# A change to a kernel

A Trainium2 kernel in raw Bass. Each change is traced through the code before it is run; then its result is given, and at the end why.

## The inputs

From the reference program:

~~~python
D_MODEL = 1024
BATCH = 1
SEQ = 256
DEPTH = 2
DEC_BATCH = 8
DEC_SEQ = 4
PAST_LEN = 1024
PAGE_SIZE = 128
N_EVEN = (DEPTH + 1) // 2
N_ODD = DEPTH // 2
EPS = 1e-6
D_A = D_MODEL // 2
CONV_A_WIDTH = 31
GDN_HEADS = 4
GDN_DK = 128
GDN_DV = 128
GDN_CONV = 4
GDN_CHUNK = 64
QKV_W = GDN_HEADS * (2 * GDN_DK + GDN_DV)
IN_AB = 2 * D_A + QKV_W + GDN_HEADS * GDN_DV + 2 * GDN_HEADS
C_PATTERNS = ((128, 1), (512, 4), (2048, 16))
N_GROUPS = len(C_PATTERNS)
C_HEADS = 8
C_HD = D_MODEL // C_HEADS
ROT_DIM = C_HD // 4
ROPE_THETA = 500000.0
ATT_BLOCK = 128
IN_C = 3 * N_GROUPS * C_HEADS * C_HD
PEER_HEADS = 8
N_KEYS = 128
N_EXPERTS = N_KEYS * N_KEYS
PEER_TOPK = 16
PEER_DKEY = 128
PEER_HALF = PEER_DKEY // 2
PEER_BLOCK = 128
PLE_DIM = 256
kernel_name = 'hybrid_conv_delta_dilated_peer_decode_step'
~~~

The reference program's inputs, by name, type and shape:

~~~text
x_prompt: float32 [1, 256, 1024]
x_sample: float32 [8, 4, 1024]
state_conv_a: float32 [1, 8, 30, 512]
state_conv_qkv: float32 [1, 8, 3, 1536]
state_delta: float32 [1, 8, 4, 128, 128]
cache_kv_w128: float32 [1, 8, 128, 2, 8, 128]
cache_kv_w512: float32 [1, 8, 512, 2, 8, 128]
cache_kv_w2048: float32 [1, 8, 1024, 2, 8, 128]
p_prompt: float32 [2, 1, 256, 256]
p_sample: float32 [2, 8, 4, 256]
norm_mix: float32 [2, 1024]
norm_ffn: float32 [2, 1024]
norm_ple: float32 [2, 1024]
norm_final: float32 [1024]
w_in_ab: float32 [1, 1024, 3080]
conv_a_w: float32 [1, 31, 512]
conv_a_b: float32 [1, 512]
ln_a_g: float32 [1, 512]
ln_a_b: float32 [1, 512]
conv_qkv_w: float32 [1, 4, 1536]
a_log: float32 [1, 4]
dt_bias: float32 [1, 4]
gdn_norm_g: float32 [1, 128]
w_out_ab: float32 [1, 1024, 1024]
w_in_c: float32 [1, 1024, 9216]
w_out_c: float32 [1, 1024, 1024]
peer_wq: float32 [2, 1024, 1024]
peer_keys: float32 [2, 8, 2, 128, 64]
peer_u: float32 [2, 16384, 1024]
peer_v: float32 [2, 16384, 1024]
ple_gate: float32 [2, 1024, 1024]
ple_proj: float32 [2, 256, 1024]
~~~

## The kernel

This version passes the check below. Parts that the changes do not touch are left out, as marked.

~~~python
from contextlib import ExitStack
from itertools import chain
import numpy as np
import concourse.bass as bass
from concourse import mybir
F32 = mybir.dt.float32
U32 = mybir.dt.uint32
ALU = mybir.AluOpType
ACT = mybir.ActivationFunctionType
AX_X = mybir.AxisListType.X
D = 1024
KC = D // 128
SEQ, DEC_B, DEC_T = 256, 8, 4
# ... lines 14 to 47 left out
class Phase:
# ... lines 49 to 56 left out
    def sb(self, name, shape, dt=F32):
        return self.ctx.enter_context(self.nc.sbuf_tensor(f"{self.name}_{name}", shape, dt))
    def ps(self, name, shape):
        return self.ctx.enter_context(self.nc.psum_tensor(f"{self.name}_{name}", shape, F32))
# ... lines 61 to 112 left out
def first_norm_phase(nc, K, T, hT, ahead):
    x, xs, h, hs, ident = K["x"], K["xs"], K["h"], K["hs"], K["ident"]
    with ExitStack() as ctx:
        P = Phase(nc, ctx, "n0")
        gain, gain_s, four = P.sb("gain", [128, D]), P.sb("gain_s", [128, 256]), P.sb("four", [128, 128])
        st = P.sb("st", [128, 3, 4])
        pt = [P.ps(f"pt{t}", [128, D]) for t in range(2)] + [P.ps("pt2", [128, 512])]
        p_sum = P.ps("p_sum", [128, 512])
# ... lines 121 to 125 left out
        with nc.Block() as block:
            @block.sync
            def _(sp):
# ... lines 129 to 134 left out
                sp.dma_start(gain[:], broadcast_rows(T["norm_mix"][0:1, :], D)).then_inc(gain_in, 16)
# ... lines 136 to 143 left out
            def _(dve):
# ... lines 145 to 154 left out
                ch.step(V.tensor_scalar(st[:, 0:2, 1:2], st[:, 0:2, 0:1], 1.0 / D, EPS, ALU.mult, ALU.add))
                dve.wait_ge(sum_ready, 1)
                ch(V.tensor_scalar(st[:, 2, 1:2], p_sum[:, 0:1], 1.0 / D, EPS, ALU.mult, ALU.add))
# ... lines 158 to 182 left out
            def _(act):
                act.wait_ge(x_in[1], 16)
                nc.scalar.activation(h[:, 1, :], x[:, 1, :], ACT.Square, accum_out=st[:, 1, 0:1]).then_inc(square_done, 1)
                act.wait_ge(mean_ready, 1)
                nc.scalar.activation(st[:, :, 2:3], st[:, :, 1:2], ACT.Sqrt).then_inc(root_ready, 1)
                act.wait_ge(cols_ready, 1)
                nc.scalar.activation(hT[:, :, 0:128], pt[0][:].rearrange("q (k c) -> q k c", k=KC), ACT.Copy)
                act.wait_ge(cols_ready, 3)
                for half in range(2):
                    nc.scalar.activation(hT[:].rearrange("p (j e) n -> p e j n", e=2)[:, half, :, SEQ:],
                                         pt[2][:, half * 128:half * 128 + 128].rearrange("p (j n) -> p j n", j=4),
# ... lines 194 to 200 stand in the diff
    FIRST_QKV, FIRST_OUT = 8, 20
    LEVELS = (6, 6, 2)
    UPDATE_AT = (4, 6, 6, 4)
    GATES, CROSS, CHAIN = 0, 10, 24
    level_key = lambda lev: 12 + 2 * lev
    class Lanes:
        def __init__(self, lanes):
            self.heads = [[next(lane), i, lane] for i, lane in enumerate(lanes)]
        def run(self, limit=None):
            while self.heads:
                first = min(self.heads, key=lambda e: e[:2])
                if limit is not None and first[0] >= limit:
                    return
                first[0] = next(first[2], None)
                if first[0] is None:
                    self.heads.remove(first)
    with ExitStack() as ctx:
        P = Phase(nc, ctx, "mix0")
# ... lines 219 to 232 left out
        ca = mixT[:, 0:4, :]
# ... lines 234 to 250 left out
        Lm = lambda t, lev: first_lm[:, t, lev] if lev < 2 else later_lm[:, t, lev - 2]
        windows = P.sb("windows", [128, DEC_B, DEC_T, CAW])
        R, R_s = P.sb("solved", [128, 2, 4, 2, 128]), P.sb("solved_s", [128, 2, 128])
        S0 = P.sb("S_sample", [128, DEC_B, 4, 128])
        kd, kd_s = P.sb("k_decay", [128, 2, 4, 128]), P.sb("k_decay_s", [128, 128])
        qe = P.sb("q_exp", [128, 2, 4, 128])
        qz, wz = P.sb("q_wide_s", [128, DEC_B, 4, 32]), P.sb("w_wide_s", [128, DEC_B, 4, 32])
        M = conv[:].rearrange("p c n -> p (c n)")[:, 0:1536].rearrange("p (m h n) -> p m h n", m=3, h=GH)
# ... lines 259 to 266 stand in the diff
        cross_of = [b.rearrange("q (h s c) -> q h s c", h=4, s=2) for b in bank]
        G = lambda k: cst[:, k * 128:k * 128 + 128]
        sum_to, sum_all, sum_to_s, sum_all_s = (G(k) for k in range(4))
        mask_s = [G(4), G(5)]
        C = lambda k: cst[:, 768 + k * CHUNK:832 + k * CHUNK]
        incl, mask, id64 = C(0), [C(1 + lev) for lev in range(6)], C(7)
        first_in, q_in, a_in, delta_in, state_in = (
            P.sem(n) for n in ("first_in", "q_in", "a_in", "delta_in", "state_in"))
# ... lines 275 to 283 left out
        sig_done, glu_done, gate_done, ca_ready, mean_ready, centred, spare_ready, var_ready, ln_args, ln_root, ya_ready, ya_done = (
            P.sem(n) for n in ("sig_done", "glu_done", "gate_done", "ca_ready", "mean_ready", "centred", "spare_ready",
                               "var_ready", "ln_args", "ln_root", "ya_ready", "ya_done"))
# ... lines 287 to 294 left out
        cleared, qz_done, wS_ready, vs_done, os_ready, os_copied, oT_ready, vm_done, s_update, s_added = (
            P.sem(n) for n in ("cleared", "qz_done", "wS_ready", "vs_done", "os_ready", "os_copied", "oT_ready",
                               "vm_done", "s_update", "s_added"))
# ... lines 298 to 303 left out
        acc_of = lambda j: bank[6 + j % 2][:, 0:NTOK]
        wpiece = wring[:].rearrange("p c k n -> p (c k n)").rearrange("p (s k n) -> p s k n", s=4, k=KC)
        spare = lambda c: (sig if c < 2 else sqs)[:, c % 2, :]
# ... lines 307 to 314 left out
        with nc.Block() as block:
            @block.sync
            def _(sp):
                late = list(rolls)
# ... lines 319 to 336 left out
                for s in range(4, 12):
                    sp.wait_ge(col_ready, 2 * (s - 3))
                    sp.dma_start(wpiece[:, s % 4], T["w_ab"][:, s]).then_inc(w_in[s % 4], 16)
# ... lines 340 to 347 left out
            def _(pe):
                mm = nc.tensor.matmul
                def column(j):
                    s = j // 2
                    if j % 2 == 0:
                        pe.wait_ge(w_in[s % 4], 16 * (s // 4 + 1))
# ... lines 354 to 365 left out
                def sums(i):
# ... lines 367 to 372 left out
                    mm(bank[0][0:8, 0:NTOK], win[:, 7 - m:15 - m], sqs[:, i % 2, :], start=(i == 0), stop=(i == 7)
                       ).then_inc(sum_step, 1)
                def widen(i):
# ... lines 376 to 379 left out
                    mm(bank[1 + i % 5][:, 0:NTOK], over(ident[0:8, m], 1, 128), rs[:], start=True, stop=True
                       ).then_inc(wide_ready, 1)
                def tile(t):
                    a, b, o = bank[2 * t], bank[2 * t + 1], TILES[t][0]
# ... lines 384 to 435 left out
                    yield CHAIN
                    pe.wait_ge(xx_done[t], 6)
                    pe.wait_ge(rv_done[t], 1)
                    for hd in range(GH):
                        for c in range(2):
                            r = half(c)
                            last = mm(bank[2 * t + hd // 2][r, hd % 2 * 256:hd % 2 * 256 + 256], XX[r, t, 0, hd, :],
                                      R[r, t, hd, :, :], start=True, stop=True)
                    last.then_inc(solved[t], 1)
                def samples():
                    a, b = bank[4], bank[5]
# ... lines 447 to 495 left out
                    nc.tensor.transpose(bank[6][:, 0:128], os_[:], ident[:]).then_inc(oT_ready, 1)
                    for hd in range(GH):
                        r = slice(32 * hd, 32 * hd + 32)
                        yield (23.2, CHAIN + 1.7, CHAIN + 5.5, CHAIN + 8.5)[hd]
# ... lines 500 to 504 left out
                        elif hd == 2:
                            pe.wait_ge(s_added, 2)
                        else:
                            pe.wait_ge(s_added, 3)
                            pe.wait_ge(m_done, 3)
                            pe.wait_ge(q_done, 2)
                        for hf in range(2):
                            last = mm(bank[UPDATE_AT[hd] + hf], kd_s[r, :], vm[r, hf * 4:hf * 4 + 4, :],
                                      start=True, stop=True)
                        last.then_inc(s_update, 1)
                def columns():
                    key = CROSS + 1.5
                    for j in (21, 22, 23):
                        steps = column(j)
                        yield key
                        if j == 22:
                            pe.wait_ge(tail_q_out, 1)
                        if j == 23:
                            pe.wait_ge(tail_q_out, 3)
                            pe.wait_ge(tail_a_out, 1)
                        for _ in range(KC):
                            yield key
                            next(steps)
                            key += 0.5
                        for _ in steps:
                            pass
                def branch():
                    yield 20.6
                    pe.wait_ge(gate_done, 3)
                    pe.wait_ge(ca_ready, 1)
                    for c in range(4):
                        last = mm(bank[6][:, 0:NTOK], ones[:], ca[:, c, :], start=(c == 0), stop=(c == 3))
                    last.then_inc(mean_ready, 1)
                    yield 21.6
                    pe.wait_ge(centred, 4)
                    for c in range(4):
                        pe.wait_ge(spare_ready, c + 1)
                        last = mm(bank[6][:, 0:NTOK], ones[:], spare(c), start=(c == 0), stop=(c == 3))
                    last.then_inc(var_ready, 1)
                def tails():
                    for part, key, at in ((0, 13.2, 6), (1, 16.4, 7), (2, 18.6, 7)):
                        yield key
                        if part == 0:
                            pe.wait_ge(last_q_ready, 2)
                            pe.wait_ge(gate_done, 1)
                        elif part == 1:
                            pe.wait_ge(gate_done, 2)
                        else:
                            pe.wait_ge(tail_a_out, 1)
                        for c in range(4):
                            last = nc.tensor.transpose(bank[at][0:27, c * 128:c * 128 + 128],
                                                       last_q[:, 4 * part + c, :], ident[:])
                        last.then_inc(tail_q_ready, 1)
                        if part == 1:
                            yield 17.6
                            pe.wait_ge(last_a_ready, 2)
                            pe.wait_ge(tail_q_out, 2)
                            for c in range(4):
                                last = nc.tensor.transpose(bank[7][0:62, c * 128:c * 128 + 128], last_a[:, c, :], ident[:])
                            last.then_inc(tail_a_ready, 1)
# ... lines 565 to 594 left out
                def main():
                    yield CHAIN + 1
# ... lines 597 to 602 left out
                    pe.wait_ge(s_added, 1)
# ... lines 604 to 606 left out
                    yield CHAIN + 2
# ... lines 608 to 612 left out
                    yield CHAIN + 3
# ... lines 614 to 617 left out
                    yield CHAIN + 4
# ... lines 619 to 626 left out
                    yield CHAIN + 5
# ... lines 628 to 631 left out
                    for part in range(2):
                        yield CHAIN + 6 + part
# ... lines 634 to 638 left out
                        for hd in range(GH):
                            last = mm(bank[0][0:8, cols], win[:, 7 - hd:15 - hd], sqr[:, hd, cols], start=(hd == 0),
                                      stop=(hd == GH - 1))
                        last.then_inc(osum_ready, 1)
                    yield CHAIN + 8
                    pe.wait_ge(m_done, 3)
                    carry(3, 2)
                    yield CHAIN + 9
                    pe.wait_ge(orecip_done, 1)
                    pe.wait_ge(og_done, 1)
                    for hd in range(GH):
                        last = mm(heads[1][:, hd, :], over(ident[0:8, hd], 1, 128), rs[:, 0:128], start=True, stop=True)
                    last.then_inc(owide_ready, 1)
                    yield CHAIN + 10
                    pe.wait_ge(orecip_done, 2)
                    pe.wait_ge(og_done, 2)
                    pe.wait_ge(state_out, 4)
                    for hd in range(GH):
# ... lines 657 to 662 stand in the diff
                for t, (o, p) in enumerate(TILES[0:2]):
                    for k in range(KC):
                        mm(bank[0][0:p, t * 8:t * 8 + 8], hT[:, k, o:o + p], wab[:, k, :], start=(k == 0), stop=(k == KC - 1))
                for k in range(KC):
                    for hd in range(GH):
# ... lines 668 to 674 stand in the diff
                lanes.run(CROSS)
                for j in range(6, 11):
                    whole(j)
                for j in range(11, 19):
                    whole(j)
                    sums(j - 11)
                whole(19)
                whole(20)
                for i in range(8):
                    widen(i)
                lanes.run()
            @block.scalar
            def _(act):
                ch = Chain(act, act_steps)
                A = nc.scalar.activation
                def take(i):
                    ci, acc = QC[i], acc_of(FIRST_QKV + i)
# ... lines 692 to 694 left out
                    ch.step(A(pq[:, ci, 3:], acc[:, 0:SEQ], ACT.Copy))
                    ch.settle()
                    A(sq[:, ci, :, 3:], acc[:, SEQ:].rearrange("p (b t) -> p b t", b=DEC_B), ACT.Copy
# ... lines 698 to 706 left out
                def exps(t):
# ... lines 708 to 713 left out
                    else:
                        A(eg_s[:], bank[5][:, 0:128], ACT.Exp)
# ... lines 716 to 721 left out
                def gate_out(c):
                    act.wait_ge(col_ready, FIRST_OUT + c + 1)
                    A(mixT[:, 4 + c, :], acc_of(FIRST_OUT + c), ACT.Silu).then_inc(gate_done, 1)
                def tile(t):
                    for lev in range(1, 6):
                        yield level_key(lev) + 0.5
                        act.wait_ge(p_ready[t], lev + 1)
                        A(P1[:, t], low[2 * t], ACT.Copy).then_inc(p_copied[t], 1)
                    yield CHAIN + 0.5
                    act.wait_ge(solved[t], 1)
                    A(R[:, t, 2:4], bank[2 * t + 1].rearrange("p (h s n) -> p h s n", h=2, s=2), ACT.Copy
                      ).then_inc(uw_done[t], 1)
# ... lines 734 to 740 left out
                def samples():
                    yield 23.35
                    act.wait_ge(oT_ready, 1)
                    A(sqr[:, :, SEQ:], bank[6][:, 0:128].rearrange("p (h n) -> p h n", h=GH), ACT.Square
                      ).then_inc(sqr_s_done, 1)
                def branch():
                    yield 21.2
                    for c in range(4):
                        act.wait_ge(centred, c + 1)
                        A(spare(c), ca[:, c, :], ACT.Square).then_inc(spare_ready, 1)
                    yield 22.2
                    act.wait_ge(ln_args, 1)
                    A(mean, mean, ACT.Sqrt).then_inc(ln_root, 1)
                    yield CHAIN + 2.7
                    act.wait_ge(ya_ready, 1)
                    for c in range(4):
                        A(ca[:, c, :], ca[:, c, :], ACT.Silu, scale=wa[:, c, 32:33], bias=wa[:, c, 33:34]).then_inc(ya_done, 1)
                    yield CHAIN + 4.7
                    A(gt[0:8, 0, 0:1], scale8[:], ACT.Sqrt)
                def tails():
                    yield 12.95
                    A(last_a[:, :, 0:30], pa[:, :, SEQ:SEQ + 30], ACT.Copy).then_inc(last_a_ready, 1)
                    A(last_a[:, :, 30:62].rearrange("p c (b t) -> p c b t", b=DEC_B),
                      sa[:, :, :, 30:34], ACT.Copy).then_inc(last_a_ready, 1)
                    for part, key, at in ((0, 13.7, 6), (1, 16.7, 7), (2, 19.1, 7)):
                        yield key
                        act.wait_ge(tail_q_ready, part + 1)
                        A(tail_q[:, part * 512:part * 512 + 512], bank[at][0:27, :], ACT.Copy).then_inc(tail_q_out, 1)
                        if part == 1:
                            yield 18.1
                            act.wait_ge(tail_a_ready, 1)
                            A(tail_a, bank[7][0:62, :], ACT.Copy).then_inc(tail_a_out, 1)
                def main():
                    for n, at in ((0, 0), (1, 2), (2, 0)):
                        yield CHAIN + 1.5 + n
                        act.wait_ge(state_ready, n + 1)
                        A(S[:, n], heads[at], ACT.Copy).then_inc(state_out, 1)
                    for part, at in ((0, 1), (1, 3)):
                        yield CHAIN + 4.5 + part
                        act.wait_ge(o_ready, part + 1)
                        A(sqr[:, :, part * 128:part * 128 + 128].rearrange("p h (c n) -> p c h n", c=2),
                          bank[at].rearrange("p (c h n) -> p c h n", c=2, h=GH), ACT.Square).then_inc(sqr_done, 1)
                    for part in range(2):
                        yield CHAIN + 7 + part
                        act.wait_ge(oargs_done, part + 1)
                        A(rs[:, PART[part]], rs[:, PART[part]], ACT.Sqrt).then_inc(oroot_done, 1)
                    yield CHAIN + 9
                    act.wait_ge(state_ready, 4)
                    A(S[:, 3], heads[2], ACT.Copy).then_inc(state_out, 1)
# ... lines 790 to 810 left out
                Lanes([tile(0), tile(1), main(), gates(), samples(), branch(), tails()]).run()
                act.wait_ge(ya_done, 4)
            @block.gpsimd
            def _(pool):
# ... lines 815 to 857 left out
                pool.dma_start(wring[:, 0], T["w_out0"][:, 0]).then_inc(w_out_in[0], 16)
                pool.wait_ge(col_ready, 24)
                pool.dma_start(wring[:, 1], T["w_out0"][:, 1]).then_inc(w_out_in[1], 16)
# ... lines 861 to 866 left out
                for h in range(GH):
                    pool.wait_ge(s_added, h + 1)
                    pool.dma_start(T["out_delta_s"][0][:, h].rearrange("b k v -> k b v"), S0[:, :, h, :]
                                   ).then_inc(states_stored, 16)
                pool.wait_ge(state_out, 4)
                pool.dma_start(T["out_delta_p"][0, 0].rearrange("h k v -> k h v"), S[:, 3]).then_inc(states_stored, 16)
            @block.vector
            def _(dve):
# ... lines 875 to 896 left out
                def glu(c):
                    dve.wait_ge(col_ready, 2 * c + 2)
                    dve.wait_ge(sig_done, c + 1)
                    acc, s = acc_of(2 * c + 1), sig[:, c % 2, :]
                    ch.step(TT(pa[:, c, 30:], acc[:, 0:SEQ], s[:, 0:SEQ], ALU.mult))
                    ch.step(TT(sa[:, c, :, 30:], acc[:, SEQ:].rearrange("p (b t) -> p b t", b=DEC_B),
# ... lines 903 to 934 left out
                def normalize(i):
                    dve.wait_ge(wide_ready, i + 1)
                    dve.wait_ge(silu_done, i + 1)
                    TT(conv[:, QC[i], :], conv[:, QC[i], :], bank[1 + i % 5][:, 0:NTOK], ALU.mult).then_inc(norm_done, 1)
                def tile(t):
                    o = TILES[t][0]
                    a, b = bank[2 * t], heads[2 * t + 1]
# ... lines 942 to 988 left out
                    yield CHAIN + 0.5
                    dve.wait_ge(solved[t], 1)
                    V.tensor_copy(R[:, t, 0:2], a.rearrange("p (h s n) -> p h s n", h=2, s=2)).then_inc(uw_done[t], 1)
                def samples():
                    a, b = bank[4], bank[5]
# ... lines 994 to 1044 left out
                    for h in range(GH):
                        if h == 1:
                            yield CHAIN + 0.9
# ... lines 1048 to 1052 left out
                            STT(out=og[:, :, SEQ:], in0=bank[6][:, 0:128].rearrange("p (h n) -> p h n", h=GH), scalar=gn[:, 0:1],
                                in1=mixT[:, 4:8, SEQ:], op0=ALU.mult, op1=ALU.mult).then_inc(og_s_done, 1)
                        yield (23.7, CHAIN + 4, CHAIN + 6.7, CHAIN + 11.7)[h]
# ... lines 1056 to 1060 left out
                        last.then_inc(s_added, 1)
                def branch():
                    key = level_key(0) + 0.6
                    yield key
                    for _ in convolve(11):
                        yield key
                    step = (20.3 - key) / len(taps)
                    while taps:
                        key += step
                        yield key
                        tap()
                    yield 20.4
                    ch.settle()
                    dve.wait_ge(samples_done, 4)
                    dve.sem_inc(ca_ready, 1)
                    yield 20.9
                    dve.wait_ge(mean_ready, 1)
                    for c in range(4):
                        STT(out=ca[:, c, :], in0=bank[6][:, 0:NTOK], scalar=-1.0 / D_A, in1=ca[:, c, :],
                            op0=ALU.mult, op1=ALU.add).then_inc(centred, 1)
                    yield 21.9
                    dve.wait_ge(var_ready, 1)
                    TS(mean, bank[6][:, 0:NTOK], 1.0 / D_A, EPS, ALU.mult, ALU.add).then_inc(ln_args, 1)
                    yield 22.55
                    dve.wait_ge(ln_root, 1)
                    ch(V.reciprocal(mean, mean))
                    yield CHAIN + 3.6
                    dve.wait_ge(centred, 4)
                    for c in range(4):
                        ch.step(TT(ca[:, c, :], ca[:, c, :], mean, ALU.mult))
                    ch.settle()
                    dve.sem_inc(ya_ready, 1)
# ... lines 1093 to 1099 left out
                def main():
                    yield CHAIN + 1
# ... lines 1102 to 1108 left out
                    yield CHAIN + 2.5
# ... lines 1110 to 1116 left out
                    yield CHAIN + 3.5
                    dve.wait_ge(q_ready, 2)
                    TT(qe[:, 1, :, half(0)], qe[:, 1, :, half(0)], low[4], ALU.subtract).then_inc(q_done, 1)
                    for part, at in ((0, 1), (1, 3)):
                        yield CHAIN + 4.6 + part
# ... lines 1122 to 1124 left out
                        for c in range(2):
                            cols = slice(part * 128 + c * CHUNK, part * 128 + (c + 1) * CHUNK)
                            last = STT(out=og[:, :, cols], in0=(low, high)[c][at], scalar=gn[:, 0:1],
                                       in1=mixT[:, 4:8, cols], op0=ALU.mult, op1=ALU.mult)
# ... lines 1129 to 1132 left out
                    for part in range(2):
                        yield CHAIN + 6.5 + part
                        dve.wait_ge(osum_ready, part + 1)
                        TS(rs[:, PART[part]], bank[0][0:8, PART[part]], 1.0 / GD, EPS, ALU.mult, ALU.add).then_inc(oargs_done, 1)
                    for part in range(2):
                        yield CHAIN + (7.4, 8.9)[part]
                        dve.wait_ge(oroot_done, part + 1)
                        V.reciprocal(rs[:, PART[part]], rs[:, PART[part]]).then_inc(orecip_done, 1)
                    for part in range(2):
                        yield CHAIN + 10.5 + part
                        dve.wait_ge(owide_ready, part + 1)
                        dve.wait_ge(og_done, part + 1)
                        if part:
                            dve.wait_ge(og_s_done, 1)
                            wide = banks[:, 0:2048].rearrange("p (a n) -> p a n", a=2)[:, :, 0:320].rearrange(
                                "p a (h n) -> p a h n", h=2)
                            pair = lambda ap: ap.rearrange("p (a h) n -> p a h n", a=2)
                            ch.step(TT(pair(mixT[:, 4:8, PART[1]]), pair(og[:, :, PART[1]]), wide, ALU.mult))
                        else:
                            ch.step(TT(mixT[:, 4:8, PART[0]], og[:, :, PART[0]], heads[1], ALU.mult))
# ... lines 1153 to 1158 left out
                for t in range(2):
                    ch.step(V.tensor_copy(ab[:, t, :], bank[0][:, t * 8:t * 8 + 8]))
                ch.step(V.tensor_copy(ab[:, 2, :].rearrange("p (a h) -> p a h", h=4)[:, :, 0], bank[0][:, 16:18]))
# ... lines 1162 to 1175 left out
                lanes = Lanes([tile(0), tile(1), samples(), main(), branch()])
                lanes.run(CROSS)
# ... lines 1178 to 1182 left out
                TS(rs[:], bank[0][0:8, 0:NTOK], 1.0, EPS, ALU.mult, ALU.add).then_inc(eps_done, 1)
# ... lines 1184 to 1192 left out
                lanes.run()
RING = 10
PAIR = 2 * TOPK
DIAGS = 4
PAIRS = [(g, hp) for g in (0, 1) for hp in range(PH // 2)] + [(2, 0)]
N_SLOTS = len(PAIRS) * PAIR
FIRST = (0, 4 * PAIR, 8 * PAIR)
LAST = (4 * PAIR - 1, 8 * PAIR - 1, N_SLOTS - 1)
QUERY_AT = {1: 4, 3: 5, 5: 6, 7: 7, **{12 + 8 * i: 8 + i for i in range(PH)}}
NORMS = [("ffn", 0), ("ffn", 2), ("ffn", 1), ("ple", 0), ("next", 0), ("ple", 1), ("next", 1), ("ple", 2), ("next", 2)]
# ... lines 1203 to 1209 stand in the diff
    group_of = lambda n: PAIRS[n // PAIR][0]
    at = {which: i for i, which in enumerate(NORMS)}
    turned = [which for which in NORMS if which[0] != "next" or not last_layer]
    turn_at = {which: i for i, which in enumerate(turned)}
    with ExitStack() as ctx:
        P = Phase(nc, ctx, f"tail{layer}")
        four, iota = P.sb("four", [128, 128]), P.sb("iota", [128, 16])
        qT, keysT = P.sb("qT", [128, PH, NTOK]), P.sb("keysT", [128, PH, NKEY])
# ... lines 1218 to 1228 left out
        st = P.sb("stats", [128, len(NORMS), 4])
        gain_a, gain_b, gain_s = P.sb("gain_a", [128, D]), P.sb("gain_b", [128, D]), P.sb("gain_s", [128, 3, 256])
        w_big = P.sb("w_big", [128, 2 * KC * 512])
        pT, sg = P.sb("pT", [128, 2, NTOK]), P.sb("gate_ple", [128, 2, 512])
        ring = P.sb("ring", [128, RING - 4, 2 * D])
        flat = wring[:].rearrange("p c k n -> p (c k n)")
        home = {6: 2, 7: 3, 8: 0, 9: 1}
        slot = lambda r: flat[:, home[r] * 2 * D:(home[r] + 1) * 2 * D] if r in home else ring[:, r, :]
# ... lines 1237 to 1243 stand in the diff
        w_gate_in = [P.sem(f"w_gate_in{c}") for c in range(2)]
        landed = [P.sem(f"landed{r}") for r in range(RING)]
        gain_in, gain_s_in, four_in, next_in, const_in, ple_in, w_emb_in, hs_in, stored = (
            P.sem(n) for n in ("gain_in", "gain_s_in", "four_in", "next_in", "const_in", "ple_in", "w_emb_in", "hs_in", "stored"))
        added, part_ready, sum_ready, mean_ready, root_ready, rows_ready, cols_ready, hT_ready = (
            P.sem(n) for n in ("added", "part_ready", "sum_ready", "mean_ready", "root_ready", "rows_ready",
                               "cols_ready", "hT_ready"))
        o_ready, q_ready, q_copied, score_ready, exp_ready, dot_ready, diag_ready, slot_done = (
            P.sem(n) for n in ("o_ready", "q_ready", "q_copied", "score_ready", "exp_ready", "dot_ready",
# ... lines 1253 to 1256 left out
        first_score = lambda i, c: (ps if i else acc[1])[:, c * 512:c * 512 + NKEY]
        queries = [(n, 0, 128) for n in range(PH)] + [(n, 128, NTOK) for n in range(PH)]
        gate_at = {(0, 0): 0, (0, 1): 1, (1, 0): 2, (1, 1): 3, (2, 0): 4}
        def gate_psum(g, c):
            if g == 2:
                return sp2[:, 0:256], acc[0][:, 512:768]
            return (sp2[:, 0:512], sp2[:, 512:1024]) if c == 0 else (acc[g][:, 0:512], acc[g][:, 512:1024])
        mark, exp_after = {}, {}
        with nc.Block() as block:
            @block.vector
            def _(dve):
# ... lines 1268 to 1279 left out
                def mean(kind, g):
# ... lines 1281 to 1284 left out
                    else:
                        dve.wait_ge(sum_ready, 1 + ("ffn", "ple", "next").index(kind))
                        src = ps[:, 0:1]
                    V.tensor_scalar(st[:, q, 1:2], src, 1.0 / D, EPS, ALU.mult, ALU.add).then_inc(mean_ready, 1)
# ... lines 1289 to 1306 left out
                def add_out(g, c):
                    if g < 2:
                        cols = slice(c * 512, (c + 1) * 512)
                        dve.wait_ge(o_ready, 1 + 3 * g + c)
                        ch.step(V.tensor_tensor(x[:, g, cols], x[:, g, cols], acc[g][:, cols], ALU.add))
                    else:
                        dve.wait_ge(o_ready, 3)
                        ch.step(V.tensor_tensor(xs[:], xs[:], sp2[:, 0:256], ALU.add))
                def add_experts(g):
                    dve.wait_ge(slot_done, LAST[g] + 1)
                    if g < 2:
                        ch.step(V.tensor_tensor(x[:, g, :], x[:, g, :], acc[g][:], ALU.add))
                    else:
                        ch.step(V.tensor_tensor(xs[:], xs[:], acc[0][:, 0:256], ALU.add))
# ... lines 1321 to 1328 left out
                def search(j):
                    s = lambda m: ps[:, score_at(m)]
# ... lines 1331 to 1471 left out
                def dot_product(n):
# ... lines 1473 to 1476 left out
                    u = slot(r)[:, 0:D]
# ... lines 1478 to 1546 left out
            def _(act):
# ... lines 1548 to 1553 left out
                def copy_columns(kind, g):
                    act.wait_ge(cols_ready, turn_at[kind, g] + 1)
                    if g < 2:
                        src = (acc[g] if kind == "ffn" else sp2)[:].rearrange("q (k c) -> q k c", k=KC)
                        A(hT[:, :, g * 128:g * 128 + 128], src, ACT.Copy).then_inc(hT_ready, 1)
                    else:
                        src = sp2[:, 512:768].rearrange("p (e j n) -> p e j n", e=2, j=4)
# ... lines 1561 to 1563 left out
                def copy_query(i):
                    n, lo, hi = queries[i]
                    act.wait_ge(q_ready, i + 1)
                    A(qT[:, n, lo:hi], sp2[:, i % 2 * 512:i % 2 * 512 + hi - lo], ACT.Copy).then_inc(q_copied, 1)
# ... lines 1568 to 1645 left out
            def _(pe):
                mm = nc.tensor.matmul
                def project_out(g, c):
                    if g == 2:
                        for k in range(KC):
                            for j in range(4):
                                last = mm(sp2[32 * j:32 * j + 32, 0:256], mixT[:, k, SEQ:NTOK],
                                          wring[:, j // 2, k, j % 2 * 256:j % 2 * 256 + 256],
                                          start=(k == 0), stop=(k == KC - 1))
# ... lines 1655 to 1661 stand in the diff
                def spread_sum(kind):
                    pe.wait_ge(part_ready, 1 + ("ffn", "ple", "next").index(kind))
                    mm(ps[:, 0:1], four[:], st[:, at[kind, 2], 0:1], start=True, stop=True).then_inc(sum_ready, 1)
                def turn(kind, g):
                    pe.wait_ge(rows_ready, at[kind, g] + 1)
                    if kind == "ffn":
                        dst = acc[g] if g < 2 else sp2
                        if g == 2:
                            pe.wait_ge(q_copied, 2)
                    else:
                        dst = sp2
# ... lines 1673 to 1685 left out
                def query(i):
# ... lines 1687 to 1691 left out
                    for k in range(KC):
                        last = mm(sp2[:, i % 2 * 512:i % 2 * 512 + hi - lo], w_query[:, n, k, :], hT[:, k, lo:hi],
# ... lines 1694 to 1705 left out
                def scores(j):
# ... lines 1707 to 1710 left out
                    for m in range(4):
                        r = slice(m % 2 * 64, m % 2 * 64 + 64)
                        for quad in range(1 if g < 2 else 4):
                            head = (hp if g < 2 else quad) * 2 + m // 2
                            q = slice(0, 128) if g < 2 else slice(quad * 32, quad * 32 + 32)
                            last = mm(ps[q, score_at(m)], qT[r, head, o:o + p], keysT[r, head, :],
                                      start=True, stop=True)
                    last.then_inc(score_ready, 1)
                def weighted_sum(n):
                    g = group_of(n)
                    v = slot(n % RING)[:, D:2 * D]
# ... lines 1722 to 1727 left out
                    if g < 2:
                        for c in range(2):
                            last = mm(acc[g][:, c * 512:(c + 1) * 512], diag[:, n % DIAGS, :],
                                      v[:, c * 512:(c + 1) * 512], start=first, stop=final)
                    else:
                        for j in range(4):
                            last = mm(acc[0][32 * j:32 * j + 32, 0:256], diag[:, n % DIAGS, 0:32],
# ... lines 1735 to 1813 left out
            def _(sp):
                if not w_out_there:
                    for c in range(2):
                        sp.dma_start(wring[:, c], T[f"w_out{layer}"][:, c]).then_inc(w_out_in[c], 16)
                sp.dma_start(gain_a[:], broadcast_rows(T["norm_ffn"][layer:layer + 1, :], D)).then_inc(gain_in, 16)
                sp.dma_start(w_query[:, 0:2], T[f"w_query{layer}"][:, 0:2]).then_inc(w_query_in[0], 16)
                sp.dma_start(four[:], T["c_four"]).then_inc(four_in, 16)
                sp.dma_start(gain_s[:], T["gain_s"][3 * layer + 1:3 * layer + 4].rearrange("a p n -> p a n")
                             ).then_inc(gain_s_in, 16)
                sp.dma_start(keysT[:], T[f"keysT{layer}"]).then_inc(const_in, 16)
                sp.dma_start(iota[:], T["c_iota"]).then_inc(const_in, 16)
                for c in range(1, 4):
                    sp.dma_start(w_query[:, 2 * c:2 * c + 2], T[f"w_query{layer}"][:, 2 * c:2 * c + 2]
                                 ).then_inc(w_query_in[c], 16)
                sp.dma_start(gain_b[:], broadcast_rows(T["norm_ple"][layer:layer + 1, :], D)).then_inc(ple_in, 16)
                sp.dma_start(pT[:], T[f"pT{layer}"]).then_inc(ple_in, 16)
                for to, frm, done in copies:
                    sp.dma_start(to, frm).then_inc(done, 16)
                sp.wait_ge(o_ready, 5)
                sp.dma_start(w_emb, T[f"w_emb{layer}"][:, 0]).then_inc(w_emb_in, 16)
# ... lines 1834 to 1840 left out
                sp.dma_start(gain_a[:], broadcast_rows(next_gain, D)).then_inc(next_in, 16)
                sp.wait_ge(q_ready, len(queries))
                for c in range(2):
                    sp.dma_start(w_gate[:, c], T[f"w_gate{layer}"][:, c]).then_inc(w_gate_in[c], 16)
# ... lines 1845 to 1853 left out
                for c, (to, frm, there) in enumerate(following):
# ... lines 1855 to 1858 left out
            def _(pool):
                if states_stored is not None:
                    pool.wait_ge(states_stored, 16 * (GH + 1))
# ... lines 1862 to 1883 left out
LATE = 6
HEAD = (4, 0)
# ... lines 1886 to 1889 left out
def dilated_phase(nc, K, T, wring, w_in, mixT, w_out_in, late_out):
    hT, h, ident = K["hT"], K["h"], K["ident"]
# ... lines 1892 to 1901 left out
    with ExitStack() as ctx:
        P = Phase(nc, ctx, "mix1")
# ... lines 1904 to 1917 left out
        acc = P.ps("acc", [128, 1024])
        turned, scores_p, units_p, wide = (P.ps("turned", [128, 512]), P.ps("scores_p", [128, 1024]),
                                           P.ps("units_p", [128, 512]), P.ps("wide", [128, 1024]))
# ... lines 1921 to 1933 left out
        acc_of = lambda n: acc[:, n % 2 * 512:n % 2 * 512 + 512]
        u_of = lambda half, n: 8 * half + n
        parts = lambda half, n: sum(1 + UNITS[i % 8][1] for i in range(u_of(half, n)))
        def scores_of(half, n):
            return acc if half and n % 2 else scores_p
# ... lines 1939 to 1950 left out
        with nc.Block() as block:
            @block.tensor
            def _(pe):
                mm = nc.tensor.matmul
                def job(n, side):
                    c, t = JOBS[n]
                    o, p = TILES[t]
                    w = wring[:, c % 2]
                    if t == 0:
                        pe.wait_ge(w_in[c % 2], 16 * (c // 2 + 1))
# ... lines 1961 to 2260 left out
            def _(act):
# ... lines 2262 to 2322 left out
                def sample_close(half):
# ... lines 2324 to 2329 left out
                    A(mixT[:, half * HH:half * HH + HH, SEQ:NTOK].rearrange("p j (b t) -> p b j t", b=DEC_B),
# ... lines 2331 to 2345 left out
                def take_out(half, n):
# ... lines 2347 to 2349 left out
                    A(mixT[:, half * HH + j, it * 128:it * 128 + 128], out_of(half, n), ACT.Copy).then_inc(out_done, 1)
# ... lines 2351 to 2407 left out
            def _(sp):
# ... lines 2409 to 2443 left out
                def copies(n):
# ... lines 2445 to 2447 left out
                copies(len(late) - sum(BESIDE.values()))
                for c in range(18):
# ... lines 2450 to 2452 left out
                    if c < 16:
                        sp.dma_start(wring[:, c % 2], T["w_qkv"][:, c + 2]).then_inc(w_in[c % 2], 16)
                    else:
                        sp.dma_start(wring[:, c % 2], T["w_out1"][:, c % 2]).then_inc(w_out_in[c % 2], 16)
                    if c == 17:
                        store(3 * c + 2)
                    copies(BESIDE.get(c, 0))
# ... lines 2460 to 2477 left out
OUTS = [("y_p", (1, SEQ, D)), ("y_s", (DEC_B, DEC_T, D)), ("conv_a_p", (1, 1, 30, D_A)),
# ... lines 2479 to 2483 left out
def build(nc, T):
    with ExitStack() as ctx:
        P = Phase(nc, ctx, "all", clears=False)
        K = {"x": P.sb("x", [128, 2, D]), "xs": P.sb("xs", [128, 256]), "ident": P.sb("ident", [128, 128]),
             "h": P.sb("h", [128, 3, D]), "hs": P.sb("hs", [128, 256]), "hT": P.sb("hT", [128, KC, NTOK]),
             "mixT": P.sb("mixT", [128, KC, NTOK])}
        x, xs, h, hT, mixT = K["x"], K["xs"], K["h"], K["hT"], K["mixT"]
        cache_out, late_out = P.sem("cache_out"), P.sem("late_out")
        rolls = [(to, frm, cache_out) for gi, samples, rows in ((1, range(DEC_B), 256), (2, range(DEC_B - LATE), 256),
                                                                (0, range(DEC_B), 128))
                 for to, frm in roll_pieces(T, gi, samples, rows)]
        rolls += [(to, frm, cache_out) for to, frm in late_pieces(T)[:EARLY]]
# ... lines 2496 to 2501 stand in the diff
                w_ab_in, w_out_in = [P0.sem(f"w_ab_in{i}") for i in range(4)], [P1.sem(f"w_out0_in{i}") for i in range(2)]
# ... lines 2503 to 2512 stand in the diff
            @block.sync
            def _(sp):
                sp.wait_ge(cache_out, 16 * len(rolls))
                sp.wait_ge(late_out, 16 * len(late_pieces(T)[EARLY:]))
def roll_pieces(T, gi, samples, rows):
    src, dst = T[f"cache_kv_w{PATTERNS[gi][0]}"][0], T[f"out_kv{gi}_s"][0]
    keep = dst.shape[1] - DEC_T
    drop = src.shape[1] - keep
    flat = lambda ap: ap.rearrange("r k h e -> r (k h e)")
    return [(flat(dst[b, r:min(r + rows, keep)]), flat(src[b, drop + r:drop + min(r + rows, keep)]))
            for b in samples for r in range(0, keep, rows)]
def roll_cache(eng, T, gi, cache_out, samples=range(DEC_B)):
# ... lines 2525 to 2527 left out
    for b in samples:
# ... lines 2529 to 2533 left out
def kernel(**inputs):
# ... lines 2535 to 2547 left out
    arrays["w_ab"] = by_rows(w[:, 0:IN_AB - 8].reshape(D, 24, 128)[:, AB_COLUMNS].reshape(D, IN_AB - 8), 256)
# ... lines 2549 to 2569 left out
    for layer in range(DEPTH):
        arrays[f"w_out{layer}"] = by_rows(np.asarray(inputs["w_out_c" if layer else "w_out_ab"][0]), 512)
        arrays[f"w_gate{layer}"] = by_rows(np.asarray(inputs["ple_gate"][layer]), 512)
        arrays[f"w_query{layer}"] = by_rows(np.asarray(inputs["peer_wq"][layer]), 128)
        arrays[f"w_emb{layer}"] = by_rows(np.asarray(inputs["ple_proj"][layer]), D)
        arrays[f"keysT{layer}"] = np.ascontiguousarray(
            np.asarray(inputs["peer_keys"][layer]).transpose(1, 3, 0, 2).reshape(128, PH, NKEY))
        p = np.concatenate([np.asarray(inputs["p_prompt"][layer, 0]), np.asarray(inputs["p_sample"][layer]).reshape(NS, PLE)])
        arrays[f"pT{layer}"] = np.ascontiguousarray(p.T.reshape(2, 128, NTOK).transpose(1, 0, 2))
        arrays[f"peer_uv{layer}"] = np.concatenate([inputs["peer_u"][layer], inputs["peer_v"][layer]], axis=1)
    arrays.update({f"c_{k}": v for k, v in shape_constants().items()})
    T = {k: nc.dram_tensor(f"in_{k}", a.shape, mybir.dt.from_np(a.dtype), kind="ExternalInput").ap()
         for k, a in arrays.items()}
# ... lines 2583 to 2587 left out
~~~

## The check

Each version is built for the chip and then run in the instruction-level simulator with its race detector on. The run must end, and the outputs must be finite and agree with the reference within bounds. A version can fail by a data race, a semaphore race, a deadlock, NaN or inf, wrong values, a read of memory that it has not written, or a refusal by the build. The simulator fills memory that was never written with NaN and refuses most reads of bytes that still belong to an earlier tile. The race detector takes semaphore waits and drains, with what follows from them, as order. Queue order serves between TensorE's matmuls and transposes, except in the row-tile case below; on another engine it does not order a compute instruction's write after an earlier compute instruction's read, whatever the distance. It also counts as data races, when nothing orders them, two engines on one PSUM bank and 32-partition quadrant, reads included; two matmuls from different row tiles of one tiling mode into one bank and quadrant; and two Pool instructions in which different Q7 cores both read or both write the same 16 partitions, the cores being counted from each operand's start partition. A wait on an engine's compute instruction covers its earlier compute instructions. Most reads of SBUF or PSUM bytes last written under another tensor's name are refused, padding included.

## Change 1, to the kernel above

~~~diff
--- before.py
+++ after.py
@@ -194,7 +194,7 @@
                                          ACT.Copy)
 QC = [4, 5, 6, 7, 0, 1, 2, 3, 8, 9, 10, 11]
 AB_COLUMNS = [4, 0, 5, 1, 6, 2, 7, 3] + [8 + n for n in QC] + [20, 21, 22, 23]
-def conv_delta_phase(nc, K, T, wring, w_in, w_out_in, mixT, rolls, states_stored):
+def conv_delta_phase(nc, K, T, wring, w_in, w_out_in, mixT, rolls, states_stored, first_acc):
     x, h, hT, ident = K["x"], K["h"], K["hT"], K["ident"]
     JOBS_A = [(kind, c) for c in range(4) for kind in ("gate", "value")]
     JOBS_A += [("qkv", i) for i in range(12)] + [("out", c) for c in range(4)]
@@ -259,8 +259,8 @@
         S = P.sb("S", [128, 4, 4, 128])
         u_s, vs, os_ = P.sb("u_s", [128, 128]), P.sb("v_new_s", [128, 128]), P.sb("o_s", [128, 128])
         og = conv[:].rearrange("p c n -> p (c n)")[:, 1536:1536 + 4 * NTOK].rearrange("p (h n) -> p h n", h=GH)
-        banks = P.ps("banks", [128, 4096])
-        bank = [banks[:, i * 512:(i + 1) * 512] for i in range(8)]
+        banks = P.ps("banks", [128, 3072])
+        bank = [(banks if i < 6 else first_acc)[:, i % 6 * 512:(i % 6 + 1) * 512] for i in range(8)]
         heads = [b.rearrange("q (h c) -> q h c", h=4) for b in bank]
         low = [b[:, 0:256].rearrange("q (h c) -> q h c", h=4) for b in bank]
         high = [b[:, 256:512].rearrange("q (h c) -> q h c", h=4) for b in bank]
@@ -657,6 +657,14 @@
                         dst = bank[hd // 2 * 2][:, hd % 2 * 160:hd % 2 * 160 + 160]
                         last = mm(dst, over(ident[0:8, hd], 1, 128), rs[:, 128:NTOK], start=True, stop=True)
                     last.then_inc(owide_ready, 1)
+                def begin_projection():
+                    yield CHAIN + 12
+                    pe.wait_ge(ya_done, 4)
+                    pe.wait_ge(s_added, 3)
+                    for c in range(2):
+                        pe.wait_ge(w_out_in[c], 16)
+                        for k in range(KC // 2):
+                            mm(bank[6 + c], mixT[:, k, 0:128], wring[:, c, k, :], start=(k == 0), stop=False)
                 whole(0)
                 whole(1)
                 pe.wait_ge(first_in, 32)
@@ -668,7 +676,7 @@
                         last = mm(bank[0][32 * hd:32 * hd + 32, 16:18], hT[:, k, SEQ:],
                                   wab[:, k, :].rearrange("p (a h) -> p h a", h=GH)[:, hd, :], start=(k == 0), stop=(k == KC - 1))
                 last.then_inc(ab_ready, 1)
-                lanes = Lanes([tile(0), tile(1), samples(), main(), branch(), tails(), columns()])
+                lanes = Lanes([tile(0), tile(1), samples(), main(), branch(), tails(), columns(), begin_projection()])
                 for j in range(2, 6):
                     whole(j)
                 pe.wait_ge(delta_in, 16 * 5)
@@ -1203,7 +1211,7 @@
 def rest(n):
     for _ in range(n):
         yield
-def tail_phase(nc, K, T, layer, wring, following, w_out_there=None, copies=(), states_stored=None):
+def tail_phase(nc, K, T, layer, wring, following, w_out_there=None, copies=(), states_stored=None, first_acc=None):
     x, xs, h, hs, hT, mixT, ident = (K[n] for n in ("x", "xs", "h", "hs", "hT", "mixT", "ident"))
     last_layer = layer == DEPTH - 1
     table = T[f"peer_uv{layer}"]
@@ -1237,7 +1245,8 @@
         w_query = w_big[:].rearrange("p (h k n) -> p h k n", h=PH, k=KC)
         w_gate = w_big[:].rearrange("p (c k n) -> p c k n", c=2, k=KC)
         w_emb = mixT[:].rearrange("p k n -> p (k n)")[:, 0:2 * D].rearrange("p (k n) -> p k n", k=2)
-        acc = [P.ps(f"acc{b}", [128, D]) for b in range(2)]
+        acc = [first_acc if b == 0 and first_acc is not None else P.ps(f"acc{b}", [128, D]) for b in range(2)]
+        begun = 0 if first_acc is None else KC // 2
         ps, sp2 = P.ps("scores_p", [128, D]), P.ps("spare", [128, D])
         w_out_in = w_out_there or [P.sem(f"w_out_in{c}") for c in range(2)]
         w_query_in = [P.sem(f"w_query_in{c}") for c in range(4)]
@@ -1655,7 +1664,7 @@
                     else:
                         if g == 0:
                             pe.wait_ge(w_out_in[c], 16)
-                        for k in range(KC):
+                        for k in range(begun if g == 0 else 0, KC):
                             last = mm(acc[g][:, c * 512:(c + 1) * 512], mixT[:, k, g * 128:g * 128 + 128],
                                       wring[:, c, k, :], start=(k == 0), stop=(k == KC - 1))
                     last.then_inc(o_ready, 1)
@@ -2496,6 +2505,8 @@
         with ExitStack() as c2:
             P1 = Phase(nc, c2, "mid")
             wring = P1.sb("wring", [128, 2, KC, 512])
+            first_bank = ExitStack()
+            first_acc = first_bank.enter_context(nc.psum_tensor("first_acc", [128, D], F32))
             with ExitStack() as c3:
                 P0 = Phase(nc, c3, "l0")
                 states_stored = P1.sem("states_stored")
@@ -2503,10 +2514,11 @@
                 wpiece = wring[:].rearrange("p c k n -> p (c k n)").rearrange("p (s k n) -> p s k n", s=4, k=KC)
                 first_norm_phase(nc, K, T, hT, [(wpiece[:, s], T["w_ab"][:, s], w_ab_in[s]) for s in range(4)])
                 conv_delta_phase(nc, K, T, wring, w_ab_in, w_out_in, mixT, rolls[:24] + rolls[24 + HEAD[0]:],
-                                 states_stored)
+                                 states_stored, first_acc)
             w_in, w_out1_in = [P1.sem(f"w_in{i}") for i in range(2)], [P1.sem(f"w_out1_in{i}") for i in range(2)]
             tail_phase(nc, K, T, 0, wring, [(wring[:, c], T["w_qkv"][:, c], w_in[c]) for c in range(2)], w_out_in,
-                       rolls[24:24 + HEAD[0]], states_stored)
+                       rolls[24:24 + HEAD[0]], states_stored, first_acc)
+            first_bank.close()
             dilated_phase(nc, K, T, wring, w_in, mixT, w_out1_in, late_out)
             tail_phase(nc, K, T, 1, wring, (), w_out1_in)
         with nc.Block() as block:
~~~

### Trace

1. The diff, hunk by hunk.
- Hunk 1: `conv_delta_phase` gains the argument `first_acc`.
- Hunk 2: `banks` shrinks to [128, 3072]; `bank[6]` and `bank[7]` become `first_acc[:, 0:512]` and `first_acc[:, 512:1024]`.
- Hunk 3: new PE lane `begin_projection` at key CHAIN + 12 = 36. It waits on `ya_done` 4, `s_added` 3 and `w_out_in[c]` 16, reads `mixT[:, 0:4, 0:128]` and `wring`, and writes `bank[6]`, `bank[7]`.
- Hunk 4: the lane joins the PE `Lanes`.
- Hunk 5: `tail_phase` gains `first_acc=None`.
- Hunk 6: `acc[0]` is `first_acc` in layer 0; `begun` = 4.
- Hunk 7: `project_out` for g = 0 starts at k = `begun`.
- Hunks 8 and 9: `first_acc` [128, 1024] is allocated before `first_norm_phase`, passed to both phases, and closed before `dilated_phase`.

2. PSUM space. The Trainium skill, "PSUM — Partial Sum Buffer", gives 8 banks of 512 fp32 per partition. `first_acc` takes 2.
- `first_norm_phase`: pt0 2, pt1 2, pt2 1, p_sum 1 = 6; with `first_acc`, 8.
- `conv_delta_phase`: 6 + 2 = 8.
- `tail_phase` 0: acc1 2, scores_p 2, spare 2, first_acc 2 = 8.
- `dilated_phase`: 2 + 1 + 2 + 1 + 2 = 8, after `first_bank.close()`.
- `tail_phase` 1: four tensors of 2 banks = 8.

Each phase fits exactly, in bytes 8 × 2048 = 16384. The release order stays nested: every phase context opened after `first_acc` exits before the close.

3. Bank views. For i = 6, 6 % 6 = 0 gives columns 0:512; for i = 7, columns 512:1024. Does any direct use of `banks` pass column 3072? The printed one is `banks[:, 0:2048]`, which is in range. The DVE add after the sample update (lines 1056 to 1060) is left out; with `UPDATE_AT` = 6 it reads two banks by an expression that is not printed, so no finding rests on it.

4. Last users of banks 6 and 7. The sample update runs `mm(bank[UPDATE_AT[hd] + hf], ...)` with `UPDATE_AT = (4, 6, 6, 4)`.
- hd 0, key 23.2: banks 4, 5.
- hd 1, key 25.7: banks 6, 7.
- hd 2, key 29.5: banks 6, 7.
- hd 3, key 32.5: banks 4, 5.

DVE increments `s_added` once per head by `last.then_inc(s_added, 1)`, so value 3 marks the end of head 2's read. Is anything else still reading these banks? DVE's read of `bank[6][:, 0:128]` into `og` (h == 1, key 24.9) and the `branch` reads (keys 20.9, 21.9) precede that instruction on DVE, and the wait covers them. ACT's reads in its lanes are `gate_out`, the `tails` copies (up to key 19.1) and the Square at 23.35; `ya_done` is raised at key 26.7, later in ACT's queue. The `gates()` keys are left out, but `gate_done` 3 is awaited by PE at 20.6. Both waits together close the write-after-read question.

5. Operands read. `mixT[:, k, 0:128]` for k = 0..3 is `ca = mixT[:, 0:4, :]`. Its last writer is `A(ca[:, c, :], ca[:, c, :], ACT.Silu, ...).then_inc(ya_done, 1)`, four times, and `pe.wait_ge(ya_done, 4)` meets the fourth. Does DVE's late product collide? It writes `mixT[:, 4:8, ...]`, disjoint from chunks 0 to 3. Shapes: lhsT [128, 128], rhs `wring[:, c, k, :]` [128, 512], both SBUF; output one bank. These are legal for TensorE.

6. `wring`. Pool fills `wring[:, 0]` and `wring[:, 1]` with `w_out0`, each with `.then_inc(w_out_in[c], 16)`. The second follows `pool.wait_ge(col_ready, 24)`. Each semaphore has one printed increment in this phase, so 16 means the whole DMA landed. For c = 0, k = 0..3, the lane reads after `w_out_in[0]` = 16; for c = 1 after `w_out_in[1]` = 16. The tail's later refill of `wring` is ordered behind tail matmuls that follow these on the PE queue.

7. Could the new waits hang? The lane is last on PE: `main` ends at key 34, `samples` at 32.5, `columns` at 11.5 + 12 = 23.5.
- `ya_done` 4 needs `ya_ready`. ACT waits for it at key 26.7 and DVE raises it at 27.6, after `ln_root`, which comes from ACT key 22.2. DVE's steps before 27.6 run unchanged, since PE adds nothing before 36.
- `s_added` 3 was already awaited by PE for hd 3.
- `col_ready` 24 comes from column 23, earlier on PE.

No engine waits on the new matmuls, so no cycle forms.

8. Semaphore lifetime. `w_out_in` belongs to `P1` ("mid") and outlives `conv_delta_phase`. The tail repeats `pe.wait_ge(w_out_in[c], 16)` on a value already 16. The clearing code of `Phase` is left out. For the phase's own `ya_done` and `s_added`, the new waits sit on PE inside the block that ends the phase, and each threshold is met by one increment of a single engine.

9. Completion of the lane. Its matmuls carry no increment. Who reads the result? DVE `add_out` after `dve.wait_ge(o_ready, 1 + 3 * g + c)`. `o_ready` rides on the k = 7 matmul of the tail. The Trainium skill, "PSUM — Partial Sum Buffer", states that matmuls start and complete in program order, so that increment also covers k = 0..3. In the phase itself DVE's head-3 read at key 35.7 concerns banks 4, 5 and its `wide` read banks 0 and 2, so no second engine touches banks 6, 7 during the lane.

10. Accumulation across the phases.
- c = 0: k = 0 has start=True and clears the bits of bank 6 on all four quadrants; k = 1..3 add.
- c = 1: the same in bank 7, which leaves bank 6's bits alone.
- Tail, g = 0: k = 4..7, `start=(k == 0)` false throughout, stop at k = 7.

The bits set by k = 0 persist, so k = 4 adds. The sum covers k = 0..7 once each, with the same `mixT` columns and `wring` halves as before. The tensor name stays `first_acc`, so no bytes change owner.

11. Does anything overwrite `acc[0]` between the halves? The printed writers are `turn("ffn", 0)`, `weighted_sum` and `gate_psum`. The first needs `rows_ready`, which follows `add_out` and hence `o_ready`; the others come after queries. `first_score` uses `ps` or `acc[1]`. The counts 1 + c for g = 0 place `project_out(0, ·)` first on the tail's PE queue. The open group therefore survives until k = 4.

12. Layer 1: `first_acc` is None, `begun` = 0, and the code is as before. After the close, `dilated_phase` takes the freed banks under new names, as it did after `acc0`; its printed `acc` is a matmul target, and its first accesses are left out.

13. Weighing. Space fits at exactly 8 banks per phase, the new waits form no cycle, and the split group sums k = 0..7. The riskiest new access is the start=True write into banks 6, 7 against DVE's read of head 2's update, closed by `pe.wait_ge(s_added, 3)`; ACT's reads are closed by `pe.wait_ge(ya_done, 4)`. The remaining doubt lies in unprinted lines: the DVE two-bank read at lines 1056 to 1060 and a group left open across a block end. The printed lines show no fault, so the forecast is a pass.

Verdict before the run: it passes the check (chance of passing: 66 in 100).

### Result

The version passed the check.

## Why change 1 passed

A near version read memory that it had not written, or went out of bounds:

~~~text
RuntimeError: Attempt to read data for psum tensor tail0_acc0 (id: 9) accessed memory that's potentially conflicting with
  - mix0_banks (line 60, 
~~~

From that version to this one (the hunks that bear on the fault; 2 others are left out):

~~~diff
--- before.py
+++ after.py
@@ -260,6 +260,6 @@
         u_s, vs, os_ = P.sb("u_s", [128, 128]), P.sb("v_new_s", [128, 128]), P.sb("o_s", [128, 128])
         og = conv[:].rearrange("p c n -> p (c n)")[:, 1536:1536 + 4 * NTOK].rearrange("p (h n) -> p h n", h=GH)
-        banks = P.ps("banks", [128, 4096])
-        bank = [banks[:, i * 512:(i + 1) * 512] for i in range(8)]
+        banks = P.ps("banks", [128, 3072])
+        bank = [(banks if i < 6 else first_acc)[:, i % 6 * 512:(i % 6 + 1) * 512] for i in range(8)]
         heads = [b.rearrange("q (h c) -> q h c", h=4) for b in bank]
         low = [b[:, 0:256].rearrange("q (h c) -> q h c", h=4) for b in bank]
@@ -1246,7 +1246,7 @@
         w_gate = w_big[:].rearrange("p (c k n) -> p c k n", c=2, k=KC)
         w_emb = mixT[:].rearrange("p k n -> p (k n)")[:, 0:2 * D].rearrange("p (k n) -> p k n", k=2)
-        sp2, ps = P.ps("spare", [128, D]), P.ps("scores_p", [128, D])
-        acc = [P.ps(f"acc{b}", [128, D]) for b in (1, 0)][::-1]
-        begun = 0 if layer else KC // 2
+        acc = [first_acc if b == 0 and first_acc is not None else P.ps(f"acc{b}", [128, D]) for b in range(2)]
+        begun = 0 if first_acc is None else KC // 2
+        ps, sp2 = P.ps("scores_p", [128, D]), P.ps("spare", [128, D])
         w_out_in = w_out_there or [P.sem(f"w_out_in{c}") for c in range(2)]
         w_query_in = [P.sem(f"w_query_in{c}") for c in range(4)]
@@ -2506,4 +2506,6 @@
             P1 = Phase(nc, c2, "mid")
             wring = P1.sb("wring", [128, 2, KC, 512])
+            first_bank = ExitStack()
+            first_acc = first_bank.enter_context(nc.psum_tensor("first_acc", [128, D], F32))
             with ExitStack() as c3:
                 P0 = Phase(nc, c3, "l0")
@@ -2513,8 +2515,9 @@
                 first_norm_phase(nc, K, T, hT, [(wpiece[:, s], T["w_ab"][:, s], w_ab_in[s]) for s in range(4)])
                 conv_delta_phase(nc, K, T, wring, w_ab_in, w_out_in, mixT, rolls[:24] + rolls[24 + HEAD[0]:],
-                                 states_stored)
+                                 states_stored, first_acc)
             w_in, w_out1_in = [P1.sem(f"w_in{i}") for i in range(2)], [P1.sem(f"w_out1_in{i}") for i in range(2)]
             tail_phase(nc, K, T, 0, wring, [(wring[:, c], T["w_qkv"][:, c], w_in[c]) for c in range(2)], w_out_in,
-                       rolls[24:24 + HEAD[0]], states_stored)
+                       rolls[24:24 + HEAD[0]], states_stored, first_acc)
+            first_bank.close()
             dilated_phase(nc, K, T, wring, w_in, mixT, w_out1_in, late_out)
             tail_phase(nc, K, T, 1, wring, (), w_out1_in)
~~~

The weakest point is the accumulation group split across two phases. `begin_projection` writes k = 0..3 into `bank[6 + c]`, and the tail adds k = 4..7 into `acc[0]` with `start=(k == 0)` false, so those matmuls add onto bytes written in the earlier phase. The deciding rule is the check's: most reads of SBUF or PSUM bytes last written under another tensor's name are refused.

Here both halves use one tensor. `(banks if i < 6 else first_acc)` maps banks 6 and 7 into `first_acc`, and `acc = [first_acc if b == 0 and first_acc is not None else ...]` hands the same tensor to the tail. It is allocated before the phases and released by `first_bank.close()` after the tail.

The near version kept `P.ps("banks", [128, 4096])` and allocated `spare`, `scores_p`, `acc1`, `acc0` in that order, which likely put `tail0_acc0` on banks 6 and 7, under a new name. The message names exactly that pair, `tail0_acc0` against `mix0_banks`. It does not name the instruction; likely the k = 4 matmul of `project_out`.

The Trainium skill, "PSUM — Partial Sum Buffer", states that the written-bits belong to physical PSUM and are shared by tensors aliasing a bank, so the near version might have summed correctly on a chip if the placement held (not run).

The trace in hindsight. The forecast was right. Step 10 decided it: the bits set at k = 0 persist and "the tensor name stays `first_acc`". One number in step 7 is off: the last key that `columns` yields is 11.5 + 23 × 0.5 = 23.0, not 23.5, and the lane at 36 is still last. Step 4 claimed more than it showed: `gate_done` 3 covers three of the four `gate_out` reads, and the fourth, of `acc_of(23)` in bank 7, is ordered only by left-out lines. Step 13 ranked the write against DVE's head-2 read as riskiest, while the near version broke on the tensor name, which step 10 closed in one line. Steps 3, 4, 6, 7, 8, 11 and 12 rested partly on left-out lines: the DVE two-bank read, the `gates()` keys and the engine behind `s_added`, the waits before the tail's refill of `wring`, the order of waits, the clearing in `Phase`, the tail's PE order, and the first accesses of `dilated_phase`. The pass settles, in the simulator, both open doubts: the two-bank read and the group left open across a block end.

To carry over. When a matmul accumulation group is started in one phase and finished in another, check that both halves address one PSUM tensor allocated outside both phases, not two tensors expected to land on the same banks. Then recount each phase's banks with that tensor held.
